# Gating of the convolution branch: work split between the GpSimd and Vector engines, and its semaphores

A Trainium2 kernel in raw Bass, reviewed for correctness before it was run.

## The reference

~~~python
import math
import jax, jax.numpy as jnp
from jax import lax
import numpy as np
D_MODEL = 1024
BATCH = 1
SEQ = 512
DEPTH = 1
DEC_BATCH = 8
DEC_SEQ = 4
PAST_LEN = 1024
PAGE_SIZE = 128
HEAD_DIM = 64
N_HEADS = (D_MODEL // 2) // HEAD_DIM
H_KV = 2
GROUP = N_HEADS // H_KV
CMP_BLOCK = 32
CMP_STRIDE = 16
CMP_HIDDEN = 2 * HEAD_DIM
SEL_BLOCK = 64
TOP_N = 16
WINDOW = 512
D_CONV = D_MODEL // 2
CONV_WIDTH = 3
D_FF = 128 * ((8 * D_MODEL // 3 + 127) // 128)
N_BUCKETS = 32
MAX_DISTANCE = 128
Q_BLOCK = 64
N_SUB = 3
EPS = 1e-6
NEG_INF = -1e9
FORCE_BONUS = 1e3
IN_SIZES = (N_HEADS * HEAD_DIM, 2 * H_KV * HEAD_DIM, 2 * H_KV * HEAD_DIM, 2 * H_KV * HEAD_DIM,
            3 * N_HEADS, D_CONV, D_CONV, D_CONV, 2 * D_MODEL)
IN_WIDTH = sum(IN_SIZES)
kernel_name = "nsa_shortconv_macaron_adaln_step"
def rms_norm(x, g):
    xf = x.astype(jnp.float32)
    y = xf * lax.rsqrt(jnp.mean(xf * xf, axis=-1, keepdims=True) + EPS)
    return (y * g.astype(jnp.float32)).astype(x.dtype)
def modulate(x, g, shift, scale):
    return rms_norm(x, g) * (1 + scale[:, None, :]) + shift[:, None, :]
def swiglu(u, w_gu, w_down):
    gate, val = jnp.split(u @ w_gu, 2, axis=-1)
    return (jax.nn.silu(gate) * val) @ w_down
def masked_softmax(s, mask):
    s = s.astype(jnp.float32)
    m = jnp.max(jnp.where(mask, s, NEG_INF), axis=-1, keepdims=True)
    e = jnp.exp(jnp.where(mask, s - m, NEG_INF))
    return e / jnp.maximum(jnp.sum(e, axis=-1, keepdims=True), 1e-30)
def rel_bucket(dist):
    n = jnp.maximum(dist, 0)
    max_exact = N_BUCKETS // 2
    nf = jnp.maximum(n, 1).astype(jnp.float32)
    large = max_exact + (jnp.log(nf / max_exact) / math.log(MAX_DISTANCE / max_exact)
                         * (N_BUCKETS - max_exact)).astype(jnp.int32)
    return jnp.where(n < max_exact, n, jnp.minimum(large, N_BUCKETS - 1))
def pos_bias(qpos, kpos, rel_bias):
    b = rel_bias[rel_bucket(qpos[:, None] - kpos[None, :])]
    b = b.reshape(b.shape[0], b.shape[1], H_KV, GROUP)
    return jnp.transpose(b, (2, 3, 0, 1)).astype(jnp.float32)
def compress_kv(rows, pe, w1, w2):
    B, L = rows.shape[:2]
    r = CMP_BLOCK // CMP_STRIDE
    n_ch = L // CMP_STRIDE
    n_c = (L - CMP_BLOCK) // CMP_STRIDE + 1
    ch = rows[:, :n_ch * CMP_STRIDE].reshape((B, n_ch, CMP_STRIDE) + rows.shape[2:])
    w1c = w1.reshape(2, r, CMP_STRIDE, HEAD_DIM, CMP_HIDDEN)
    pre = jnp.einsum('cld,clde->ce', pe, w1)[None, None, :, None, :]
    for m in range(r):
        pre = pre + jnp.einsum('bnlcgd,clde->bncge', ch[:, m:m + n_c], w1c[:, m])
    out = jnp.einsum('bncge,ced->bncgd', jax.nn.gelu(pre), w2)
    c_end = jnp.arange(n_c) * CMP_STRIDE + CMP_BLOCK - 1
    return out, c_end
def cmp_to_sel(p, n_sel):
    r_sel = SEL_BLOCK // CMP_STRIDE
    r_cmp = CMP_BLOCK // CMP_STRIDE
    left = r_cmp - 1
    right = r_sel * n_sel + r_cmp - 1 - left - p.shape[-1]
    pp = jnp.pad(p, [(0, 0)] * (p.ndim - 1) + [(left, right)])
    out = None
    for m in range(r_sel):
        for n in range(r_cmp):
            term = pp[..., m + n: m + n + r_sel * (n_sel - 1) + 1: r_sel]
            out = term if out is None else out + term
    return out
def sel_blocks(rows):
    B, L = rows.shape[:2]
    n_sel = -(-L // SEL_BLOCK)
    rows = jnp.pad(rows, ((0, 0), (0, n_sel * SEL_BLOCK - L), (0, 0), (0, 0), (0, 0)))
    return jnp.transpose(rows.reshape(B, n_sel, SEL_BLOCK, 2, H_KV, HEAD_DIM), (0, 4, 1, 2, 3, 5))
def nsa_attend(q, qpos, gates, kv_c, c_end, kv_s_blocks, kv_w, w_pos, rel_bias):
    B, Q = q.shape[:2]
    n_sel = kv_s_blocks.shape[2]
    qg = (q * HEAD_DIM ** -0.5).reshape(B, Q, H_KV, GROUP, HEAD_DIM)
    s_c = jnp.einsum('bqgrd,bngd->bgrqn', qg, kv_c[:, :, 0]) + pos_bias(qpos, c_end, rel_bias)
    p_c = masked_softmax(s_c, c_end[None, :] <= qpos[:, None])
    o_c = jnp.einsum('bgrqn,bngd->bqgrd', p_c, kv_c[:, :, 1])
    p_slc = cmp_to_sel(p_c.sum(axis=2), n_sel)
    blk = jnp.arange(n_sel)[None, :]
    cur = (qpos // SEL_BLOCK)[:, None]
    valid = blk * SEL_BLOCK <= qpos[:, None]
    forced = (blk == 0) | (blk == cur) | (blk == cur - 1)
    score = jnp.where(valid, p_slc + jnp.where(forced, FORCE_BONUS, 0.0), NEG_INF)
    _, idx = lax.top_k(score, min(TOP_N, n_sel))
    bi = jnp.arange(B)[:, None, None, None]
    gi = jnp.arange(H_KV)[None, :, None, None]
    n_keys = idx.shape[-1] * SEL_BLOCK
    sel = kv_s_blocks[bi, gi, idx].reshape(B, H_KV, Q, n_keys, 2, HEAD_DIM)
    k_pos = (idx[..., None] * SEL_BLOCK + jnp.arange(SEL_BLOCK)).reshape(B, H_KV, Q, n_keys)
    table = rel_bias.T.reshape(H_KV, GROUP, N_BUCKETS)
    b_s = jnp.moveaxis(table[gi, :, rel_bucket(qpos[None, None, :, None] - k_pos)], -1, 2)
    s_s = jnp.einsum('bqgrd,bgqkd->bgrqk', qg, sel[..., 0, :]) + b_s.astype(jnp.float32)
    p_s = masked_softmax(s_s, (k_pos <= qpos[None, None, :, None])[:, :, None])
    o_s = jnp.einsum('bgrqk,bgqkd->bqgrd', p_s, sel[..., 1, :])
    dist = qpos[:, None] - w_pos[None, :]
    s_w = jnp.einsum('bqgrd,bkgd->bgrqk', qg, kv_w[:, :, 0]) + pos_bias(qpos, w_pos, rel_bias)
    p_w = masked_softmax(s_w, (w_pos[None, :] >= 0) & (dist >= 0) & (dist < WINDOW))
    o_w = jnp.einsum('bgrqk,bkgd->bqgrd', p_w, kv_w[:, :, 1])
    g = gates.reshape(B, Q, 3, H_KV, GROUP)[..., None]
    o = g[:, :, 0] * o_c + g[:, :, 1] * o_s + g[:, :, 2] * o_w
    return o.reshape(B, Q, N_HEADS * HEAD_DIM).astype(q.dtype)
def nsa_prompt(q, kv_c_rows, kv_s_rows, kv_w_rows, gates, lw, rel_bias):
    B, T = q.shape[:2]
    kv_c, c_end = compress_kv(kv_c_rows, lw['pe_cmp'], lw['w_cmp1'], lw['w_cmp2'])
    kv_s_blocks = sel_blocks(kv_s_rows)
    n_q = T // Q_BLOCK
    band = WINDOW + Q_BLOCK
    w_idx = (jnp.arange(n_q) * Q_BLOCK)[:, None] + jnp.arange(band)[None, :]
    kv_w_pad = jnp.pad(kv_w_rows, ((0, 0), (WINDOW, 0), (0, 0), (0, 0), (0, 0)))
    kv_w_bands = jnp.moveaxis(kv_w_pad[:, w_idx], 1, 0)
    blocks = lambda t: jnp.moveaxis(t.reshape((B, n_q, Q_BLOCK) + t.shape[2:]), 1, 0)
    xs = (blocks(q), jnp.arange(T).reshape(n_q, Q_BLOCK), blocks(gates), kv_w_bands, w_idx - WINDOW)
    o = lax.map(lambda a: nsa_attend(a[0], a[1], a[2], kv_c, c_end, kv_s_blocks, a[3], a[4], rel_bias), xs)
    return jnp.moveaxis(o, 0, 1).reshape(B, T, N_HEADS * HEAD_DIM)
def nsa_sample(q, kv_c_new, kv_s_new, kv_w_new, gates, cache_c, cache_s, win_buf, page_table, lw, rel_bias):
    B, S = q.shape[:2]
    past = page_table.shape[1] * PAGE_SIZE
    gather = lambda pool: pool[page_table].reshape((B, past) + pool.shape[2:]).astype(kv_c_new.dtype)
    kv_c, c_end = compress_kv(jnp.concatenate([gather(cache_c), kv_c_new], axis=1),
                              lw['pe_cmp'], lw['w_cmp1'], lw['w_cmp2'])
    kv_s_blocks = sel_blocks(jnp.concatenate([gather(cache_s), kv_s_new], axis=1))
    kv_w = jnp.concatenate([win_buf.astype(kv_w_new.dtype), kv_w_new], axis=1)
    w_pos = past - win_buf.shape[1] + jnp.arange(kv_w.shape[1])
    qpos = past + jnp.arange(S)
    o = nsa_attend(q, qpos, gates, kv_c, c_end, kv_s_blocks, kv_w, w_pos, rel_bias)
    keep = min(WINDOW, kv_w.shape[1])
    return o, kv_w[:, kv_w.shape[1] - keep:]
def split_projection(u, w_in):
    B, T = u.shape[:2]
    p = u @ w_in
    parts = []
    off = 0
    for size in IN_SIZES:
        parts.append(p[..., off:off + size])
        off += size
    q, kc, ks, kw, gn, ch, cb, cc, mg = parts
    kv = lambda t: t.reshape(B, T, 2, H_KV, HEAD_DIM)
    return (q.reshape(B, T, N_HEADS, HEAD_DIM), kv(kc), kv(ks), kv(kw),
            jax.nn.sigmoid(gn).reshape(B, T, 3, N_HEADS), ch, cb, cc,
            jax.nn.sigmoid(mg).reshape(B, T, 2, D_MODEL))
def short_conv(h, gate_b, gate_c, w_conv, buf):
    T = h.shape[1]
    full = jnp.concatenate([buf.astype(h.dtype), gate_c * h], axis=1)
    out = w_conv[0] * full[:, 0:T]
    for k in range(1, CONV_WIDTH):
        out = out + w_conv[k] * full[:, k:k + T]
    return gate_b * out, full[:, T:]
def token_mixer(u, lw, rel_bias, past):
    B, T = u.shape[:2]
    q, kv_c, kv_s, kv_w, g_nsa, h_cv, b_cv, c_cv, g_merge = split_projection(u, lw['w_in'])
    if past is None:
        o_nsa = nsa_prompt(q, kv_c, kv_s, kv_w, g_nsa, lw, rel_bias)
        keep = min(WINDOW, T)
        win_new = kv_w[:, T - keep:]
        conv_buf = jnp.zeros((B, CONV_WIDTH - 1, D_CONV), u.dtype)
    else:
        cache_c, cache_s, win_buf, conv_buf, page_table = past
        o_nsa, win_new = nsa_sample(q, kv_c, kv_s, kv_w, g_nsa, cache_c, cache_s, win_buf, page_table, lw, rel_bias)
    y_cv, conv_new = short_conv(h_cv, b_cv, c_cv, lw['w_conv'], conv_buf)
    merged = g_merge[:, :, 0] * (o_nsa @ lw['w_nsa_out']) + g_merge[:, :, 1] * (y_cv @ lw['w_conv_out'])
    return merged @ lw['w_out'], (kv_c, kv_s, win_new, conv_new)
def decoder_layer(x, c, lw, rel_bias, past):
    B = x.shape[0]
    mod = (jax.nn.silu(c) @ lw['w_ada'] + lw['b_ada']).reshape(B, N_SUB, 3, D_MODEL)
    gn = lw['g_norm']
    h = x + 0.5 * mod[:, 0, 2][:, None] * swiglu(modulate(x, gn[0], mod[:, 0, 0], mod[:, 0, 1]),
                                                 lw['w_ffn1_gu'], lw['w_ffn1_down'])
    mix, state = token_mixer(modulate(h, gn[1], mod[:, 1, 0], mod[:, 1, 1]), lw, rel_bias, past)
    h = h + mod[:, 1, 2][:, None] * mix
    h = h + 0.5 * mod[:, 2, 2][:, None] * swiglu(modulate(h, gn[2], mod[:, 2, 0], mod[:, 2, 1]),
                                                 lw['w_ffn2_gu'], lw['w_ffn2_down'])
    return h, state
def setup_inputs(seed: int = 0) -> dict:
    key = jax.random.key(seed)
    ks = iter(jax.random.split(key, 32))
    nrm = lambda shape, scale: jax.random.normal(next(ks), shape, jnp.float32) * scale
    n_pages = PAST_LEN // PAGE_SIZE
    n_used = DEC_BATCH * n_pages
    n_phys = n_used + max(1, n_used // 4)
    win_buf = min(WINDOW, PAST_LEN)
    kv_row = (2, H_KV, HEAD_DIM)
    inputs = {
        "x_prompt": nrm((BATCH, SEQ, D_MODEL), 1.0),
        "x_sample": nrm((DEC_BATCH, DEC_SEQ, D_MODEL), 1.0),
        "cache_kv_cmp": nrm((DEPTH, n_phys, PAGE_SIZE) + kv_row, 1.0),
        "cache_kv_sel": nrm((DEPTH, n_phys, PAGE_SIZE) + kv_row, 1.0),
        "state_kv_win": nrm((DEPTH, DEC_BATCH, win_buf) + kv_row, 1.0),
        "state_conv": nrm((DEPTH, DEC_BATCH, CONV_WIDTH - 1, D_CONV), 1.0),
        "page_table": jax.random.permutation(next(ks), n_phys)[:n_used].reshape(DEC_BATCH, n_pages).astype(jnp.int32),
        "c_prompt": nrm((BATCH, D_MODEL), 1.0),
        "c_sample": nrm((DEC_BATCH, D_MODEL), 1.0),
        "w_ada": nrm((DEPTH, D_MODEL, N_SUB * 3 * D_MODEL), 0.5 * D_MODEL ** -0.5),
        "b_ada": nrm((DEPTH, N_SUB * 3 * D_MODEL), 0.02),
        "g_norm": 1.0 + nrm((DEPTH, N_SUB, D_MODEL), 0.05),
        "w_ffn1_gu": nrm((DEPTH, D_MODEL, 2 * D_FF), D_MODEL ** -0.5),
        "w_ffn1_down": nrm((DEPTH, D_FF, D_MODEL), D_FF ** -0.5),
        "w_ffn2_gu": nrm((DEPTH, D_MODEL, 2 * D_FF), D_MODEL ** -0.5),
        "w_ffn2_down": nrm((DEPTH, D_FF, D_MODEL), D_FF ** -0.5),
        "w_in": nrm((DEPTH, D_MODEL, IN_WIDTH), D_MODEL ** -0.5),
        "w_cmp1": nrm((DEPTH, 2, CMP_BLOCK, HEAD_DIM, CMP_HIDDEN), (CMP_BLOCK * HEAD_DIM) ** -0.5),
        "w_cmp2": nrm((DEPTH, 2, CMP_HIDDEN, HEAD_DIM), CMP_HIDDEN ** -0.5),
        "pe_cmp": nrm((DEPTH, 2, CMP_BLOCK, HEAD_DIM), 0.1),
        "w_conv": nrm((DEPTH, CONV_WIDTH, D_CONV), CONV_WIDTH ** -0.5),
        "w_nsa_out": nrm((DEPTH, N_HEADS * HEAD_DIM, D_MODEL), (N_HEADS * HEAD_DIM) ** -0.5),
        "w_conv_out": nrm((DEPTH, D_CONV, D_MODEL), D_CONV ** -0.5),
        "w_out": nrm((DEPTH, D_MODEL, D_MODEL), D_MODEL ** -0.5),
        "rel_bias": nrm((N_BUCKETS, N_HEADS), 0.5),
        "g_final": 1.0 + nrm((D_MODEL,), 0.05),
    }
    return inputs
def reference(x_prompt, x_sample, cache_kv_cmp, cache_kv_sel, state_kv_win, state_conv, page_table,
              c_prompt, c_sample, w_ada, b_ada, g_norm, w_ffn1_gu, w_ffn1_down, w_ffn2_gu, w_ffn2_down,
              w_in, w_cmp1, w_cmp2, pe_cmp, w_conv, w_nsa_out, w_conv_out, w_out, rel_bias, g_final):
    hp, hs = x_prompt, x_sample
    st_p, st_s = [], []
    for l in range(DEPTH):
        lw = dict(w_ada=w_ada[l], b_ada=b_ada[l], g_norm=g_norm[l], w_ffn1_gu=w_ffn1_gu[l],
                  w_ffn1_down=w_ffn1_down[l], w_ffn2_gu=w_ffn2_gu[l], w_ffn2_down=w_ffn2_down[l],
                  w_in=w_in[l], w_cmp1=w_cmp1[l], w_cmp2=w_cmp2[l], pe_cmp=pe_cmp[l], w_conv=w_conv[l],
                  w_nsa_out=w_nsa_out[l], w_conv_out=w_conv_out[l], w_out=w_out[l])
        hp, sp = decoder_layer(hp, c_prompt, lw, rel_bias, None)
        hs, ss = decoder_layer(hs, c_sample, lw, rel_bias,
                               (cache_kv_cmp[l], cache_kv_sel[l], state_kv_win[l], state_conv[l], page_table))
        st_p.append(sp)
        st_s.append(ss)
    y_prompt = rms_norm(hp, g_final)
    y_sample = rms_norm(hs, g_final)
    kv_cmp_p = jnp.stack([s[0] for s in st_p])
    kv_sel_p = jnp.stack([s[1] for s in st_p])
    kv_win_p = jnp.stack([s[2] for s in st_p])
    conv_p = jnp.stack([s[3] for s in st_p])
    kv_cmp_s = jnp.stack([s[0] for s in st_s])
    kv_sel_s = jnp.stack([s[1] for s in st_s])
    kv_win_s = jnp.stack([s[2] for s in st_s])
    conv_s = jnp.stack([s[3] for s in st_s])
    return (y_prompt, y_sample, kv_cmp_p, kv_sel_p, kv_win_p, conv_p, kv_cmp_s, kv_sel_s, kv_win_s, conv_s)
_drawn_inputs = setup_inputs
def setup_inputs(seed=0):
    import zlib
    import numpy as np
    out = dict(_drawn_inputs(seed))
    spreads = {}
    factors = {'cache_kv_cmp': 7.028, 'cache_kv_sel': 8.0, 'pe_cmp': 8.0, 'rel_bias': 5.191}
    for name, (base, spread) in spreads.items():
        noise = np.random.default_rng([zlib.crc32(name.encode()), seed]).standard_normal(out[name].shape)
        drawn = base * np.exp(spread * noise) if base else spread * noise
        out[name] = __import__('jax').numpy.asarray(drawn.astype(out[name].dtype))
    for name, factor in factors.items():
        out[name] = (out[name] * factor).astype(out[name].dtype)
    return out
~~~

## The kernel before

This version passed the check below.

Parts that the change does not touch are left out, as marked.

~~~python
from contextlib import ExitStack
import numpy as np
import concourse.bass as bass
from concourse import mybir
F32 = mybir.dt.float32
F32R = mybir.dt.float32r
I32 = mybir.dt.int32
ALU = mybir.AluOpType
ACT = mybir.ActivationFunctionType
AX = mybir.AxisListType
P = 128
D = 1024
KD = D // P
TP, NB, SQ = 512, 8, 4
TS = NB * SQ
T = TP + TS
HT = T // 2
PA = TP - HT
DFF = 2816
KF = DFF // P
HD, NH, GQ = 64, 8, 4
PAST, PAGE = 1024, 128
NPG = PAST // PAGE
NPHYS = 80
WIN = 512
NC = 63
NCP = 31
NSEL = 14
DC = 512
KC = DC // P
NMOD = 9
EPS = 1e-6
NEG = -1e9
LA = 1155
LW = WIN + SQ - 1
SEL_W = PAST + TS
WIN_W = WIN + TS
RAWS, SPLITS = 4, 2
ADAS = 2
NADA = 16
ADA_LATE = 4 * NADA
ADA_GROUPS, ADA_MID, ADA_LAST = 3, 3, 4
ADA_RING = 4
ADA_UNIT, TURN_UNIT = 8, 17
END_SUM = 6
END_TILES = [(0, 2), (2, 4), (4, 6), (6, 7), (7, 8)]
END_LATE = 3
NPAIR, PLAIN = KF, 2
STEPS = NPAIR - PLAIN
A11, A12, A22, S1, S2, S3, S4 = range(7)
SETS = {"B11": 0, "T1": 1, "T3": 2, "B21": 3, "B12": 4, "T2": 5, "T4": 6, "B22": 7}
RIGHT = {A11: "B11", A12: "B21", A22: "T4", S1: "T1", S2: "T2", S3: "T3", S4: "B22"}
PASS_BANK = {A11: 0, S2: 0, S3: 0, A22: 0, A12: 1, S1: 2, S4: 2}
MADE = ["T1", "T2", "T4", "T3"]
ORDER = [(0, j) for j in (A11, S1, S2, A12, S3)]
# ... lines 56 to 58 left out
ROUND_AT = {f + 3: [f] for f in range(6)}
ROUND_AT.update({16: [6, 7], 17: [8, 9], 18: [10, 11], 19: [12], 21: [13, 14, 15]})
GAIN_PAIR = 18
DOWN_K = [(0, 6), (6, 6), (12, 5), (17, 5)]
OFF_Q, OFF_KV, OFF_GN, OFF_H, OFF_B, OFF_C, OFF_MG = 0, 512, 1280, 1304, 1816, 2328, 2840
U_GU1 = 0
U_DN1 = U_GU1 + 2 * KF
U_WIN = U_DN1 + 4 * KD
U_CO = U_WIN + 23
U_MG = U_CO + KD
U_NSA = U_MG + 2 * KD
U_OUT = U_NSA + KD
U_GU2 = U_OUT + KD
U_DN2 = U_GU2 + 2 * KF
U_END = U_DN2 + 4 * KD
O_GU1 = 0
O_DN1 = O_GU1 + 2 * KF
O_WIN = O_DN1 + KD
O_CO = O_WIN + 23
O_NSA = O_CO + KD
O_OUT = O_NSA + KD
O_GU2 = O_OUT + KD
O_DN2 = O_GU2 + 2 * KF
PAIRS = (U_GU1, U_WIN, U_CO)
# ... lines 83 to 87 left out
WIN_BLOCK = [0, 1, 2, 3, 10, 4, 5, 6, 7, 8, 9] + list(range(11, 23))
N_GATE, N_KV = 4, 5
CONV_S = KC * NB * SQ
CONV_END = CONV_S + KC * 2
C_ID, C_J, C_M, C_X, C_JI, C_VAL, C_SUM, C_END = 0, 128, 256, 384, 448, 462, 463, 472
V_BADA, V_G, V_GF, V_WC, V_PE, V_END = 0, 72, 96, 104, 116, 148
V_PAD = V_END + 32
S_SEL, S_WIN, S_CMP, S_END = 0, SEL_W, SEL_W + WIN_W, SEL_W + WIN_W + NC
S_PARTS = [(S_CMP, S_END), (S_WIN, S_CMP), (S_SEL, S_WIN)]
def build(nc, d):
    with ExitStack() as ctx:
        def sb(stack, name, shape, dt=F32):
            return stack.enter_context(nc.sbuf_tensor(name, shape, dt))
        def sem(name):
            return ctx.enter_context(nc.semaphore(name))
# ... lines 103 to 127 left out
        mB_last = sb(ctx, "mB_last", [P, T])
        sgB = sb(ctx, "sgB", [P, 2, T])
        smod = sb(ctx, "smod", [P, 4, TS])
        cst = sb(ctx, "cst", [P, C_END])
# ... lines 132 to 209 left out
        S = sb(sr0, "S", [P, 4, 4, P])
# ... lines 211 to 213 left out
        X = sb(sr, "X", [P, 8, 2, 4, HT], F32R)
# ... lines 215 to 275 left out
        PS = ctx.enter_context(nc.psum_tensor("PS", [P, 8, 512], F32))
# ... lines 277 to 301 left out
        PE_BANK, CMP_BANK = 6, 6
        NORM_TILE = [0, P, 2 * P, 3 * P, T - P]
# ... lines 304 to 347 left out
        def wait_used(e, ug, n, i, j):
            if j == S4:
                e.wait_ge(unit_used, ug + 2 * (PLAIN + i) + 2)
            else:
                done = ORDER[:ORDER.index((i, j)) + 1]
                e.wait_ge(st_used, 6 * STEPS * n + sum(x != S4 for _, x in done))
        def mB(m):
            return mB_last[:, :] if m == KD - 1 else mB_first[:, m, :]
        def f(ap):
            return ap.bitcast(F32)
        STEPS_AT = ((0, 1, 4), (2, 3), (5, 6, 7))
        LAST_PAGES_AT = (2, 3, 5, 6)
# ... lines 360 to 376 left out
        x_sum = sem("x_sum")
        cond_in = sem("cond_in")
        ada_in = [sem(f"ada_in{i}") for i in range(ADAS)]
        ada_tile_in = [sem(f"ada_tile_in{k}") for k in range(KD)]
        ada_used = sem("ada_used")
        f_ready = sem("f_ready")
        f_copied = sem("f_copied")
        csil_zero = sem("csil_zero")
        csil_ready = sem("csil_ready")
        part_copied = sem("part_copied")
        ada_turned = sem("ada_turned")
        ada_copied = sem("ada_copied")
        mods_ready = sem("mods_ready")
        cond4_in = sem("cond4_in")
        csil4_zero = sem("csil4_zero")
        csil4_ready = sem("csil4_ready")
        pad_zero = sem("pad_zero")
        pe_part = sem("pe_part")
        pe_kept = sem("pe_kept")
        pe_ready = sem("pe_ready")
        pe_copied = sem("pe_copied")
        pre_ready = sem("pre_ready")
        hid_ready = sem("hid_ready")
        w1_summed = sem("w1_summed")
        next_made = sem("next_made")
        folded = sem("folded")
        taps_copied = sem("taps_copied")
        taps_added = sem("taps_added")
        cmp_ready = sem("cmp_ready")
        cmp_copied = sem("cmp_copied")
        raw_in = [sem(f"raw_in{i}") for i in range(RAWS)]
        hi_ready = sem("hi_ready")
        lo_ready = sem("lo_ready")
        unit_used = sem("unit_used")
        pair_half = sem("pair_half")
        st_hi = sem("st_hi")
        st_lo = sem("st_lo")
        st_used = sem("st_used")
        st_copied = sem("st_copied")
        st_ev = sem("st_ev")
        s_ready = sem("s_ready")
        t_made = sem("t_made")
        t_hi = sem("t_hi")
        t_lo = sem("t_lo")
        hi_half = sem("hi_half")
        lo_half = sem("lo_half")
        psum_free = sem("psum_free")
        silu_ready = sem("silu_ready")
        hid_hi = sem("hid_hi")
        hid_lo = sem("hid_lo")
        h_ready = sem("h_ready")
        sq_ready = sem("sq_ready")
        sq_last = sem("sq_last")
        ssq_ready = sem("ssq_ready")
        ssum_ready = sem("ssum_ready")
        ms_ready = sem("ms_ready")
        root_ready = sem("root_ready")
        rinv_ready = sem("rinv_ready")
        diag_ready = sem("diag_ready")
        spread_ready = sem("spread_ready")
        nt_ready = sem("nt_ready")
        nt_mod = sem("nt_mod")
        ns_part = sem("ns_part")
        ns_mod = sem("ns_mod")
        u_hi = sem("u_hi")
        u_lo = sem("u_lo")
        out_done = sem("out_done")
        sig_ready = sem("sig_ready")
        grev_ready = sem("grev_ready")
        conv_in = sem("conv_in")
        conv_set = sem("conv_set")
        conv_packed = sem("conv_packed")
        y_hi = sem("y_hi")
        y_lo = sem("y_lo")
        kv_out = sem("kv_out")
        gate_free = sem("gate_free")
        gated = sem("gated")
        mb_ready = sem("mb_ready")
        dchain = sem("dchain")
        gate_out = sem("gate_out")
        gate_in = sem("gate_in")
        compp_in = sem("compp_in")
        gv_ready = sem("gv_ready")
        gv_copied = sem("gv_copied")
        chp_ready = sem("chp_ready")
        prep_ready = sem("prep_ready")
        hidp_ready = sem("hidp_ready")
        cmpp_ready = sem("cmpp_ready")
        cmpp_copied = sem("cmpp_copied")
        att_bias_in = sem("att_bias_in")
        toepg_in = sem("toepg_in")
        valid_turned = sem("valid_turned")
        kv_in = [sem(f"kv_in{i}") for i in range(3)]
        v_used = sem("v_used")
        qb_ready = sem("qb_ready")
        s_work = sem("s_work")
        s_free = sem("s_free")
        s_exp = sem("s_exp")
        s_prob = sem("s_prob")
        s_sum = sem("s_sum")
        s_out = sem("s_out")
        s_max = sem("s_max")
        so_hi = sem("so_hi")
        so_lo = sem("so_lo")
        p_scores = sem("p_scores")
        p_evac = sem("p_evac")
        p_max = sem("p_max")
        p_exp = sem("p_exp")
        p_prob = sem("p_prob")
        p_tr = sem("p_tr")
        p_trc = sem("p_trc")
        p_pv = sem("p_pv")
        po_hi = sem("po_hi")
        po_lo = sem("po_lo")
        m_ready = sem("m_ready")
        m_hi = sem("m_hi")
        m_lo = sem("m_lo")
        y_out_ready = sem("y_out_ready")
        y_out_sent = sem("y_out_sent")
        win_sent = sem("win_sent")
        block = ctx.enter_context(nc.Block())
        def sample_o(o, g, hb, q):
            t0 = TP + 16 * hb
            return o[64 * g:64 * g + 64, :, t0:t0 + 16].rearrange("p r (b q) -> p q r b", q=SQ)[:, q]
        def sample_psum(g, hb, q):
            src = PS[64 * g:64 * g + 64, S_BANK, 0:P].rearrange("p (b h q) -> p q h b", b=4, h=NH)
            return src[:, SQ - 1 - q, 4 * g:4 * g + 4]
        def turned_bank(q):
            return PREP_BANK if q % 2 else S_BANK
        def prompt_psum():
            return PS[:, PV_BANK, :].rearrange("p (r q) -> p r q", r=GQ)[:, :, ::-1]
        def turned(s):
            return PS[:, 2 * s:2 * s + 2, 0:HT][:, ::-1, ::-1]
        def tile_at(i):
            return slice(T - P * i - P, T - P * i)
        def samples_at(q):
            return slice(TS - 1 - q, None, -SQ)
        KV_IN = [16 * 4, 16 * 16, 16 * 16]
        S_BANK, S_ITEMS = 7, 9
        PREP_BANK, PV_BANK, GATE_SLOT = 6, 7, 2
        TURN_BANK = (3, 6)
        S_MASK = 10
        SAMPLE_AT = {10 + k: [(0, k)] for k in range(8)}
        SAMPLE_AT[14].append((0, S_MASK))
        SAMPLE_AT.update({19: [(0, 8)], 20: [(0, 9)]})
        SAMPLE_AT.update({21 + k: [(1, k)] for k in range(5)})
        SAMPLE_AT.update({26: [(1, S_MASK)], 27: [(1, 5)], 29: [(1, 6)], 30: [(1, 7)]})
        JOBS = [(i, br, rp) for i in (0, 3, 2, 1) for br in range(3) for rp in range(2)]
        def closes(j):
            return JOBS[j][1] == 2 and JOBS[j][2] == 1
        def outputs(j):
            return sum(closes(x) for x in range(j + 1))
        def head(j, s):
# ... lines 530 to 539 left out
        GATE_DONE = {}
        step_ = 2 * KD
        for j_ in range(len(JOBS)):
            for part_, n_ in enumerate(fills(j_)):
                step_ += n_
                if step_ % KD == 0:
                    GATE_DONE[j_, part_] = step_ // KD - 1
        def short(j):
            return nkeys(*JOBS[j][:2]) <= 256
        SLOT, SLOT_HEAD = [0], []
# ... lines 550 to 562 left out
        def _(sp_):
# ... lines 564 to 641 left out
            L = LA + LW
# ... lines 643 to 732 left out
            for m in range(KD):
                load(U_NSA + m, d["w_no"][m])
                if m == 5:
                    e.wait_ge(p_pv, TR0[-1])
                    e.dma_start(cs4[:, :, :], d["cT"]).then_inc(cond4_in, 16)
                if m > 4:
                    ada4_load(m - 5)
            for m in range(KD):
                load(U_OUT + m, d["w_out"][m])
                if m < 5:
                    if m == 4:
                        e.wait_ge(m_lo, KD)
                    ada4_load(3 + m)
            ffn_loads(d["w_gu2"], d["w_dn2"], U_GU2, U_DN2)
            for a in range(2):
                for x, (k0, k1) in enumerate(END_TILES):
                    e.wait_ge(y_out_ready, len(END_TILES) * a + x + 1)
                    e.dma_start(d["yT"][k0:k1, :, HT * a:HT * a + HT].rearrange("k p t -> p k t"),
                                h[:, k0:k1, HT * a:HT * a + HT]).then_inc(y_out_sent, 16)
            e.wait_ge(y_out_sent, 16 * 2 * len(END_TILES))
            e.wait_ge(out_done, 2 * 16)
            e.wait_ge(kv_out, 6 * 16)
            e.wait_ge(win_sent, 16 * KD)
            e.wait_ge(gate_in, 24 * 16)
        @block.gpsimd
        def _(e):
            e.memset(csil[:, :, :], 0.0).then_inc(csil_zero, 1)
            e.memset(vec[:, V_END:V_PAD], 0.0).then_inc(pad_zero, 1)
            e.memset(ones[:, :], 1.0)
            def weight_sums():
                for c, w, landed in ((0, w1_0, comp_in), (1, w1_1, comp1_in)):
                    e.wait_ge(landed, 16)
                    e.tensor_tensor(w1_sum[:, c], w[:, 0:8, :], w[:, 8:16, :], ALU.add).then_inc(w1_summed, 1)
            def add_taps(p):
                e.wait_ge(taps_copied, p)
                e.tensor_tensor(taps[:, 0:2, :], taps[:, 0:2, :], taps[:, 2:3, :].broadcast_to([P, 2, P]), ALU.add
                                ).then_inc(taps_added, 1)
            def sum_squares(n):
                e.memset(ssq[:, :], 0.0).then_inc(ssq_ready, 1)
                if n == 0:
                    e.wait_ge(x_in[0], 16)
                    for k in range(4):
                        e.wait_ge(ssq_ready, 1 + k)
                        e.tensor_tensor(sq[:, :], h[:, k, :], h[:, k, :], ALU.mult).then_inc(sq_ready, 1 if k < 3 else 4)
                        e.wait_ge(sq_ready, 1 + k)
                        e.tensor_tensor(ssq[:, :], ssq[:, :], sq[:, :], ALU.add).then_inc(ssq_ready, 1 if k < 3 else 4)
                        if k == 1:
                            add_taps(1)
                    return
                with e.Fori(0, KD - 3 if n == 2 else KD - 1) as k:
                    if n:
                        e.wait_ge(h_ready, (0, 0, KD, 2 * KD + 2)[n] + 1 + k)
                    e.wait_ge(ssq_ready, 8 * n + (n == 3) + 1 + k)
                    e.tensor_tensor(sq[:, :], h[:, bass.ds(k, 1), :].rearrange("p o t -> p (o t)"),
                                    h[:, bass.ds(k, 1), :].rearrange("p o t -> p (o t)"), ALU.mult).then_inc(sq_ready, 1)
                    e.wait_ge(sq_ready, 7 * n + (n == 3) + 1 + k)
                    e.tensor_tensor(ssq[:, :], ssq[:, :], sq[:, :], ALU.add).then_inc(ssq_ready, 1)
                if n == 2:
                    e.wait_ge(sq_ready, 20)
                    e.tensor_tensor(ssq[:, :], ssq[:, :], sq[:, :], ALU.add).then_inc(ssq_ready, 1)
                    for a in range(2):
                        e.wait_ge(sq_ready, 21 + a)
                        e.tensor_tensor(ssq[:, side(a)], ssq[:, side(a)], sq[:, side(a)], ALU.add).then_inc(ssq_ready, 1)
            def modulate_samples(n):
                for k in range(KD):
                    c = 8 * n + k
                    t3 = normed(n, k)[:, TP:T].rearrange("p (b q) -> p b q", b=NB)
                    s3 = smod[:, k % 4, :].rearrange("p (b q) -> p b q", b=NB)
                    gain = mods[:, 24 * n + 8 + k, 1:NMOD].unsqueeze(2).broadcast_to([P, NB, SQ])
                    shift = mods[:, 24 * n + k, 1:NMOD].unsqueeze(2).broadcast_to([P, NB, SQ])
                    e.wait_ge(nt_ready, c + (KD if n == 2 else 0) + 1)
                    e.tensor_tensor(s3, t3, gain, ALU.mult).then_inc(ns_part, 1)
                    e.wait_ge(ns_part, c + 1)
                    e.tensor_tensor(t3, s3, shift, ALU.add).then_inc(ns_mod, 1)
            for n in range(4):
                if n == 2:
                    for m in range(KD):
                        e.wait_ge(gate_free, m + 1)
                        e.wait_ge(psum_free, O_CO + m + 1)
                        e.tensor_tensor(sgB[:, m % 2, :], sgB[:, m % 2, :], mB(m), ALU.mult).then_inc(gated, 1)
                        e.wait_ge(gated, m + 1)
                        e.tensor_tensor(mB(m), mB(m), sgB[:, m % 2, :], ALU.add).then_inc(mb_ready, 1)
                    e.wait_ge(mb_ready, KD)
                    e.wait_ge(p_pv, TR0[-1])
                    e.memset(csil4[:, :, :], 0.0).then_inc(csil4_zero, 1)
                    for m in range(KD - 2):
                        e.wait_ge(psum_free, O_NSA + m + 1)
                        e.tensor_tensor(work(m), work(m), mB(m), ALU.add).then_inc(m_ready, 1)
                if n > 0:
                    e.wait_ge(ssum_ready, n + (n == 3))
                else:
                    weight_sums()
                sum_squares(n)
                if n == 0:
                    for p in range(2, 6):
                        add_taps(p)
                if n == 3:
                    e.wait_ge(ssq_ready, 8 * n + 9)
                    e.wait_ge(sq_last, 5)
                    e.tensor_tensor(ssq[:, 0:HT], ssq[:, 0:HT], rinv[:, 0:HT], ALU.add).then_inc(end_added, 1)
                if n < 3:
                    e.wait_ge(mods_ready, n + 1)
                    modulate_samples(n)
                if n == 0:
                    for p in range(6, 8):
                        add_taps(p)
                if n == 1:
                    e.wait_ge(psum_free, O_WIN + 22)
                    e.tensor_copy(conv_st[:, 0:CONV_S].rearrange("p (c b q) -> p c b q", c=KC, b=NB),
                                  fulls[:, :, :, 2:2 + SQ]).then_inc(conv_packed, 1)
                    e.tensor_copy(conv_st[:, CONV_S:CONV_END].rearrange("p (c j) -> p c j", c=KC),
                                  fullp[:, :, TP:TP + 2]).then_inc(conv_packed, 1)
        @block.scalar
        def _(e):
            e.dma_start(cs[:, :, :], d["cT"]).then_inc(cond_in, 16)
            e.dma_start(oneh[:, :], d["oneh"]).then_inc(bias_in, 16)
            e.dma_start(relx[:, :], d["relx"]).then_inc(bias_in, 16)
            def ada0_load(k):
                e.dma_start(ada0[:, k, :, :], d["w_ada"][0:4, :, k, :].rearrange("l p n -> p l n")
                            ).then_inc(ada_tile_in[k], 16)
            page_regs_a = [e.alloc_register(f"page_a{j}") for j in range(NPG)]
            def second_pages(t):
                j0 = 16 * t + NPG
                e.load(page_regs_a, ptab[0:1, j0:j0 + NPG])
                for j in range(NPG):
                    r = e.snap(page_regs_a[j], min_val=0, max_val=NPHYS - 1)
                    e.dma_start(cache_rows(t)[:, NPG + j].rearrange("p a b c n -> p (a b c n)"),
                                d["cmp_pages"][bass.ds(r, 1)].rearrange("o p n -> (o p) n")
                                ).then_inc(ch_third_in if t == 3 else ch_second_in, 16)
            e.wait_ge(ptab_in, 16)
            second_pages(0)
            e.dma_start(vec[:, 0:V_END], d["vec"]).then_inc(vec_in, 16)
            e.dma_start(cst[:, :], d["cst"]).then_inc(consts_in, 16)
            e.dma_start(w2[:, :, :], d["w2"]).then_inc(w2_in, 16)
            e.wait_ge(cond_in, 16)
            e.wait_ge(csil_zero, 1)
            e.activation(csil[:, :, 0:NMOD], cs[:, :, :], ACT.Silu).then_inc(csil_ready, 1)
            def position_bias():
                e.wait_ge(pe_part, 1)
                e.activation(part0[:, 0:2 * P], PS[:, PE_BANK, 0:2 * P], ACT.Copy).then_inc(pe_kept, 1)
                e.wait_ge(pe_ready, 1)
                e.activation(peb[:, :], PS[:, PE_BANK, 2 * P:2 * P + 2], ACT.Copy).then_inc(pe_copied, 1)
            def cache_hidden(p):
                t, c = divmod(p, 2)
                if p == 0:
                    e.wait_ge(pe_copied, 1)
                elif t:
                    e.wait_ge(cmp_ready, t)
                e.wait_ge(pre_ready, p + 1)
                if p == 0:
                    pre = PS[:, 4, 1:257].rearrange("p (g b n) -> p g b n", g=2, b=2)
                    for g in range(2):
                        ins = e.activation(hid[:, c, g, :, 0:NC], pre[:, g, :, 0:NC],
                                           ACT.Gelu_apprx_tanh, bias=peb[:, c:c + 1])
                    ins.then_inc(hid_ready, 1)
                    return
                e.wait_ge(hid_ready, p)
                e.activation(taps[:, :, :].rearrange("p s n -> p (s n)"), PS[:, 4 + p % 2, 0:3 * P], ACT.Copy
                             ).then_inc(taps_copied, 1)
                if p in (1, 3):
                    second_pages((p + 3) // 2)
                if p == 1:
# ... lines 895 to 1223 left out
            def gate(x):
                e.wait_ge(unit_used, U_MG + x + 1)
                if x < KD:
                    if x >= 2:
                        e.wait_ge(mb_ready, x - 1)
                    dst = sgB[:, x % 2, :]
                else:
                    dst = sgA[:, x - KD, :]
                e.activation(halves(dst), out2(GATE_SLOT), ACT.Tanh, scale=0.5).then_inc(gate_free, 1)
                split(U_MG + x + 2)
            def p_exp_head(j, r):
# ... lines 1235 to 1251 left out
            def gate_at(j, place):
                if (j, place) in GATE_DONE:
                    gate(GATE_DONE[j, place])
            gate(0)
            s_summed(1)
# ... lines 1257 to 1300 left out
        def _(e):
# ... lines 1302 to 1920 left out
                    br = n - 10
                    e.wait_ge(gv_ready, br + 1)
                    e.tensor_copy(vn[:, br, 0:4, :], PS[:, PREP_BANK, :].rearrange("p (t c) -> p t c", t=4)
                                  ).then_inc(gv_copied, 1)
                elif n == 13:
                    e.wait_ge(cmpp_ready, 1)
                    e.tensor_copy(kcp[:, :], PS[:, PREP_BANK, 2 * P:2 * P + NCP])
                    e.tensor_copy(vcp[:, :], PS[0:NCP, PREP_BANK, 3 * P:4 * P]).then_inc(cmpp_copied, 1)
                elif n == 15:
                    e.wait_ge(gv_ready, 3)
                    e.tensor_copy(vn[0:TS, :, 4, :], PS[0:TS, PREP_BANK, 0:2 * P].rearrange("p (b c) -> p b c", b=2))
                    e.tensor_copy(gq[:, :, :], PS[:, PREP_BANK, 2 * P:2 * P + 96].rearrange("p (t c) -> p t c", t=4)
                                  ).then_inc(gv_copied, 1)
                for step in SAMPLE_AT.get(n, []):
                    s_step(*step)
                if n:
                    lo(U_WIN + n + 2)
                else:
                    lo_second(U_WIN + 2)
                if n >= 11:
                    ct, what = divmod(n - 11, 3)
                    if what == 1:
                        e.wait_ge(psum_free, O_WIN + n + 1)
                        taps(ct)
                    elif what == 2:
                        e.wait_ge(y_hi, ct + 1)
                        e.tensor_tensor(yl[:, ct, :], tmp[:, 1, :], f(yh[:, ct, :]), ALU.subtract).then_inc(y_lo, 1)
            lo_first(U_CO + 2)
            for m in range(KD):
                e.wait_ge(unit_used, U_CO + m + 1)
                if m == 0:
                    e.wait_ge(kv_out, 6 * 16)
                    e.wait_ge(conv_packed, 2)
                e.tensor_copy(halves(mB(m)), out2((23 + m) % 3)).then_inc(psum_free, 1)
                if m:
                    lo(U_CO + m + 2)
                else:
                    lo_second(U_CO + 2)
                for step in SAMPLE_AT.get(23 + m, []):
                    s_step(*step)
            def p_add(j):
                i, br, _ = JOBS[j]
                n = nkeys(i, br)
                if j >= 3:
                    e.wait_ge(p_tr, TR0[j - 2])
                if j == 0:
                    e.wait_ge(toepg_in, 32)
                for s in range(GQ):
                    g, r = head(j, s)
                    e.wait_ge(p_scores, GQ * j + (GQ if short(j) else s + 1))
                    e.tensor_tensor_reduce(sp[j % 3][:, s, 0:n], score_psum(j, s),
                                           toep_g[g][:, r, toep_cols(i, br)],
                                           1.0, -3e38, ALU.add, ALU.max, stp[:, j % 3, 2, s:s + 1]).then_inc(p_evac, 1)
                e.wait_ge(p_evac, GQ * (j + 1))
                e.tensor_scalar(stp[:, j % 3, 0, :], stp[:, j % 3, 2, :], -1.0, None, ALU.mult).then_inc(p_max, 1)
            def p_scale(j):
                i, br, rp = JOBS[j]
                n = nkeys(i, br)
                s = stp[:, j % 3]
                gates = gq[:, i, 8 * br:8 * br + 8].rearrange("p (g a b) -> p a b g", g=2, a=2)[:, rp]
                e.wait_ge(p_exp, GQ * (j + 1))
                chain(e.tensor_scalar(s[:, 3, :], s[:, 1, :], 1e-30, None, ALU.max))
                chain(e.reciprocal(s[:, 4, :], s[:, 3, :]))
                chain(e.tensor_tensor(s[:, 5, :].rearrange("p (b g) -> p b g", b=2),
                                      s[:, 4, :].rearrange("p (b g) -> p b g", b=2), gates, ALU.mult))
                if br == 0 and i == 0:
                    e.wait_ge(valid_turned, 1)
                    chain(e.tensor_scalar(s[:, 5, :], s[:, 5, :], cst[:, C_VAL:C_VAL + 1], None, ALU.mult))
                for r in range(GQ):
                    e.tensor_scalar(sp[j % 3][:, r, 0:n], sp[j % 3][:, r, 0:n], s[:, 5, r:r + 1], None,
                                    ALU.mult).then_inc(p_prob, 1)
            def p_output(j):
                i = JOBS[j][0]
                e.wait_ge(po_hi, outputs(j))
                e.tensor_tensor(ol[:, :, P * i:P * i + P], prompt_psum(), f(oh[:, :, P * i:P * i + P]), ALU.subtract
                                ).then_inc(po_lo, 1)
            p_add(0)
            lo(U_MG + 2)
            s_output(1)
            for j in range(len(JOBS)):
                if j + 1 < len(JOBS):
                    p_add(j + 1)
                p_scale(j)
                if j == 0:
                    lo(U_MG + 3)
                elif closes(j - 1):
                    p_output(j - 1)
                for part_ in range(len(fills(j - 1)) if j else 0):
                    if (j - 1, part_) in GATE_DONE:
                        lo(U_MG + GATE_DONE[j - 1, part_] + 2)
            p_output(len(JOBS) - 1)
            lo(U_NSA + 1)
            def merged_lo(m):
                e.wait_ge(m_hi, m + 1)
                e.tensor_tensor(ml[:, m, :], work(m), f(mh[:, m, :]), ALU.subtract).then_inc(m_lo, 1)
            for m in range(KD):
                if m < KD - 1:
                    lo(U_NSA + m + 2)
                e.wait_ge(unit_used, U_NSA + m + 1)
                if m >= 4:
                    e.wait_ge(m_lo, m - 3)
                e.scalar_tensor_tensor(out=halves(work(m)), in0=halves(sgA[:, m, :]), scalar=1.0, in1=out2(m % 4),
                                       op0=ALU.add, op1=ALU.mult).then_inc(psum_free, 1)
                if m >= KD - 2:
                    e.wait_ge(psum_free, O_NSA + m + 1)
                    e.wait_ge(m_ready, m)
                    e.tensor_tensor(work(m), work(m), mB(m), ALU.add).then_inc(m_ready, 1)
                if m > 1:
                    merged_lo(m - 2)
            merged_lo(KD - 2)
            merged_lo(KD - 1)
            lo(U_OUT + 1)
            for m in range(KD - 2):
                lo(U_OUT + m + 2)
                e.wait_ge(unit_used, U_OUT + m + 1)
                residual(m, 0, 24 + 16, m % 4, O_OUT, KD)
            norm_halves()
            keep_part(ADA_LAST)
            gate_units(U_GU2, U_DN2, O_GU2, 1, 2)
            e.wait_ge(mods_ready, 4)
            down(U_DN2, O_DN2, 48 + 16, 2 * KD + 2)
            end_norm(O_DN2, 48 + 16)
        @block.tensor
        def _(e):
            mm = e.matmul
            e.wait_ge(bias_in, 32)
            for c in range(4):
                a, b = 512 * c, min(512 * c + 512, LA + LW)
                if c >= 2:
                    e.wait_ge(f_copied, c - 1)
                mm(PS[0:NH, 2 + c % 2, 0:b - a], relx[:, :], oneh[:, a:b], start=True, stop=True).then_inc(f_ready, 1)
            def position_bias():
                e.wait_ge(comp1_in, 16)
                e.wait_ge(pad_zero, 1)
                e.wait_ge(vec_in, 16)
                for c in range(2):
                    for kt in range(16):
                        q = kt % 4
                        ins = mm(PS[32 * q:32 * q + 32, PE_BANK, P * c:P * c + P],
                                 vec[:, V_PE + 16 * c + kt:V_PE + 16 * c + kt + 32], (w1_0, w1_1)[c][:, kt, :],
                                 start=kt < 4, stop=kt >= 12, skip_group_check=True)
                ins.then_inc(pe_part, 1)
            def position_total():
                e.wait_ge(pe_kept, 1)
                for c in range(2):
                    ins = mm(PS[:, PE_BANK, 2 * P + c:2 * P + c + 1], part0[:, P * c:P * c + P], cst[:, C_SUM:C_SUM + 1],
                             start=True, stop=True)
                ins.then_inc(pe_ready, 1)
            def compress(p, products=range(24)):
                t, c = divmod(p, 2)
                if products[0] == 0:
                    e.wait_ge(w1_summed, c + 1)
                    e.wait_ge(folded, p)
                    if p >= 2:
                        e.wait_ge(hid_ready, p - 1)
                w1 = (w1_0, w1_1)[c]
                for x in products:
                    kind, lp = divmod(x, 8)
                    rows = cache_rows(t)[:, :, lp, c, :, :]
                    w, moving, slot = ((w1_sum[:, c, lp, :], rows[:, :, :, 1:8:2], 2),
                                       (w1[:, lp, :], rows[:, :, :, 0:8:2], 0),
                                       (w1[:, 8 + lp, :], next_rows(t)[:, :, lp, c, :, :], 1))[kind]
                    ins = mm(PS[:, 4 + p % 2, P * slot:P * slot + P].rearrange("p (g j n) -> p g j n", g=2, n=4),
                             w, moving.rearrange("p j g n -> p g j n"),
                             start=(x == 0), stop=(x == 23), skip_group_check=True)
                if products[-1] == 23:
                    ins.then_inc(pre_ready, 1)
            def compress_first():
                e.wait_ge(comp_in, 16)
                for b in range(2):
                    js = slice(NPG * b, NPG * b + NPG)
                    if b == 0:
                        e.wait_ge(ch_in[0], 16 * NPG)
                    else:
                        e.wait_ge(ch_second_in, 16 * NPG)
                    for x in range(16):
                        m, lp = divmod(x, 8)
                        ins = mm(PS[:, 4, 1 - m:257 - m].rearrange("p (g j n) -> p g j n", g=2, n=8)[:, :, js],
                                 w1_0[:, 8 * m + lp, :],
                                 cache_rows(0)[:, js, lp, 0, :, :].rearrange("p j g n -> p g j n"),
                                 start=(x == 0), stop=(x == 15), skip_group_check=True)
                ins.then_inc(pre_ready, 1)
            def compressed(t):
# ... lines 2104 to 2543 left out
            for m in range(KD):
                if m > 1:
                    e.wait_ge(psum_free, O_CO + m - 2)
                    unit(U_CO + m, (23 + m) % 3, tiles(yh), tiles(yl), 0, True, True)
                elif m == 0:
                    e.wait_ge(psum_free, O_CO - 1)
                    two_units(U_CO, (23 % 3, 24 % 3), tiles(yh), tiles(yl), (y_lo, 0))
                for step in SAMPLE_AT.get(23 + m, []):
                    s_step(*step)
            chunk = [0]
            def fill(n):
                for _ in range(n):
                    x, k = divmod(chunk[0], KD)
                    chunk[0] += 1
                    if k == 0:
                        e.wait_ge(lo_ready, U_MG + x + 1)
                        if x:
                            e.wait_ge(gate_free, x)
                        else:
                            e.wait_ge(psum_free, O_CO + KD - 1)
                    o = out2(GATE_SLOT)
                    for w, u in ((wh, uh2), (wh, ul2), (wl, uh2)):
# ... lines 2566 to 2609 left out
            s_step(1, 8)
            e.wait_ge(psum_free, O_CO + KD)
            for s in range(GQ):
                p_score(0, s)
# ... lines 2614 to 2618 left out
            for j in range(len(JOBS)):
                more = j + 2 < len(JOBS)
                if more:
                    for s in range(GQ if short(j + 2) else 3):
                        p_score(j + 2, s)
                for part_, n in enumerate(fills(j)):
                    trs = range(TR0[j] + 2 * part_, min(TR0[j] + 2 * part_ + 2, TR0[j + 1]))
                    for tr in trs:
                        p_turn(j, tr)
                    last = j == len(JOBS) - 1
                    fill(n // 2 if last else n)
                    if part_ == 0 and more and not short(j + 2):
                        p_score(j + 2, 3)
                    for tr in trs:
# ... lines 2633 to 2637 left out
            for m in range(KD):
                if m == GATE_SLOT:
                    e.wait_ge(gate_free, 2 * KD)
                elif m >= 4:
                    e.wait_ge(psum_free, O_NSA + m - 3)
# ... lines 2643 to 2673 left out
_OUTS = {
# ... lines 2675 to 2677 left out
_SCRATCH = {"F": (NH, LA + LW), "toep": (P, NH, 512), "gscr": (24, TS)}
# ... lines 2679 to 2736 left out
def _program(nc, arrays):
    d = {}
    for name, a in arrays.items():
        d[name] = nc.dram_tensor("in_" + name, a.shape, mybir.dt.from_np(a.dtype), kind="ExternalInput").ap()
    for name, shape in _OUTS.items():
        d[name] = nc.dram_tensor("out_" + name, shape, F32, kind="ExternalOutput").ap()
    for name, shape in _SCRATCH.items():
        d[name] = nc.dram_tensor("scr_" + name, shape, F32, kind="Internal").ap()
# ... lines 2745 to 2755 left out
~~~

## The change

The convolution branch `mB(m)` must be multiplied by one plus the tanh gate before it joins the attention branch. The work moves from two GpSimd instructions per tile, a product and a sum, to one Vector `scalar_tensor_tensor` computing `(sgB + 1) * mB` in place. Each call follows the `lo` split that already depends on the same gate step, so Vector should see almost no new waiting. GpSimd keeps only the `csil4` clear and the first six merge additions, and the semaphore `gated` disappears.

~~~diff
--- before.py
+++ after.py
@@ -449,9 +449,8 @@
         y_hi = sem("y_hi")
         y_lo = sem("y_lo")
         kv_out = sem("kv_out")
         gate_free = sem("gate_free")
-        gated = sem("gated")
         mb_ready = sem("mb_ready")
         dchain = sem("dchain")
         gate_out = sem("gate_out")
         gate_in = sem("gate_in")
@@ -805,17 +804,11 @@
                     e.wait_ge(ns_part, c + 1)
                     e.tensor_tensor(t3, s3, shift, ALU.add).then_inc(ns_mod, 1)
             for n in range(4):
                 if n == 2:
-                    for m in range(KD):
-                        e.wait_ge(gate_free, m + 1)
-                        e.wait_ge(psum_free, O_CO + m + 1)
-                        e.tensor_tensor(sgB[:, m % 2, :], sgB[:, m % 2, :], mB(m), ALU.mult).then_inc(gated, 1)
-                        e.wait_ge(gated, m + 1)
-                        e.tensor_tensor(mB(m), mB(m), sgB[:, m % 2, :], ALU.add).then_inc(mb_ready, 1)
-                    e.wait_ge(mb_ready, KD)
                     e.wait_ge(p_pv, TR0[-1])
                     e.memset(csil4[:, :, :], 0.0).then_inc(csil4_zero, 1)
+                    e.wait_ge(mb_ready, KD)
                     for m in range(KD - 2):
                         e.wait_ge(psum_free, O_NSA + m + 1)
                         e.tensor_tensor(work(m), work(m), mB(m), ALU.add).then_inc(m_ready, 1)
                 if n > 0:
@@ -1993,22 +1986,31 @@
                 i = JOBS[j][0]
                 e.wait_ge(po_hi, outputs(j))
                 e.tensor_tensor(ol[:, :, P * i:P * i + P], prompt_psum(), f(oh[:, :, P * i:P * i + P]), ALU.subtract
                                 ).then_inc(po_lo, 1)
+            def branch_gated(m):
+                e.wait_ge(gate_free, m + 1)
+                e.wait_ge(psum_free, O_CO + m + 1)
+                e.scalar_tensor_tensor(out=mB(m), in0=sgB[:, m % 2, :], scalar=1.0, in1=mB(m),
+                                       op0=ALU.add, op1=ALU.mult).then_inc(mb_ready, 1)
             p_add(0)
             lo(U_MG + 2)
+            branch_gated(0)
             s_output(1)
             for j in range(len(JOBS)):
                 if j + 1 < len(JOBS):
                     p_add(j + 1)
                 p_scale(j)
                 if j == 0:
                     lo(U_MG + 3)
+                    branch_gated(1)
                 elif closes(j - 1):
                     p_output(j - 1)
                 for part_ in range(len(fills(j - 1)) if j else 0):
                     if (j - 1, part_) in GATE_DONE:
                         lo(U_MG + GATE_DONE[j - 1, part_] + 2)
+                        if GATE_DONE[j - 1, part_] < KD:
+                            branch_gated(GATE_DONE[j - 1, part_])
             p_output(len(JOBS) - 1)
             lo(U_NSA + 1)
             def merged_lo(m):
                 e.wait_ge(m_hi, m + 1)
@@ -2023,8 +2025,9 @@
                                        op0=ALU.add, op1=ALU.mult).then_inc(psum_free, 1)
                 if m >= KD - 2:
                     e.wait_ge(psum_free, O_NSA + m + 1)
                     e.wait_ge(m_ready, m)
+                    e.wait_ge(mb_ready, KD)
                     e.tensor_tensor(work(m), work(m), mB(m), ALU.add).then_inc(m_ready, 1)
                 if m > 1:
                     merged_lo(m - 2)
             merged_lo(KD - 2)
~~~

## The check

The check is the build for the chip, then a run in the instruction-level simulator with its race detector on. The run must end, and the outputs must be finite and agree with the reference within bounds. The ways it can end:

A. it passes
B. a data race: two accesses to the same memory (SBUF, PSUM or DRAM) that nothing orders, a PSUM bank conflict among them
C. a semaphore race: a wait that different increments can meet, or an increment or clear that is not ordered with a wait and can change what the wait sees
D. deadlock or hang: instructions wait on each other for ever, whether the build finds the cycle, the simulator stops, or the run times out
E. NaN or inf turns up in an output or on the way
F. wrong values: finite, but they differ from the reference by more than the check allows
G. a read of memory that was never written or still holds another tile's data, or an access out of bounds
H. the build refuses the kernel: no space, an operand or instruction that the hardware rules do not allow, or a check of the builder such as low-precision accumulation
I. the chip stops the program with an error

## The review, before the run

The change moves the only reader of `sgB` and the only in-place writer of `mB` to another engine. Cyclic waits are therefore the first risk, followed by lost ordering.

**Deadlock, Scalar against Vector.** `gate(x)` for 2 <= x < 8 waits `mb_ready >= x - 1`, which `branch_gated(x - 2)` now supplies.
- `gate(x)` first waits `unit_used >= U_MG + x + 1`. PE reaches that only after `e.wait_ge(lo_ready, U_MG + x + 1)`, so `lo(U_MG + x)` has run.
- In all three call sites `lo(U_MG + g + 2)` stands directly before `branch_gated(g)`. With g = x - 2, the needed instruction is the next one on Vector.
- `branch_gated(g)` waits `gate_free >= g + 1`. `gate(g)` issues its Tanh before `split(U_MG + g + 2)`, and the preceding `lo` subtracts the result of that split. The wait is nearly met on arrival.
- Its other wait, `psum_free >= O_CO + g + 1`, counts Vector copies that are earlier in Vector's own program.

No cycle remains for g = 0 (before `s_output(1)`), g = 1 (j = 0) or g = 2..7 (the loop).

**Counts.** `GATE_DONE` starts at step 16, so its first entry is gate 2. Gates 0 and 1 have explicit calls. Gate 7 completes at chunk 64 of 128. Vector's loop covers `fills(0)` to `fills(22)`, and only the final gate is left to the separate `lo(U_NSA + 1)`, where U_NSA + 1 = U_MG + 17. The guard `< KD` gives exactly eight calls in order, so `mb_ready` ends at 8 = KD. All eight increments come from one engine, so no wait can be met by a wrong increment. `gate_free` still rises only on Scalar, to 16.

**sgB, two slots.** Scalar writes slot m % 2, and Vector reads it after `gate_free >= m + 1`. `gate(m + 2)` overwrites it only after `mb_ready >= m + 1`, the completion of that read. Gates 8 and above write `sgA`, so slots 0 and 1 are not reused after m = 6 and 7.

**mB.** Vector fills it from PSUM with a `psum_free` increment, then reads it in `branch_gated`. The Trainium skill's VectorE page says program order alone does not make a same-engine read-after-write safe. The explicit `psum_free` wait covers this one. GpSimd reads tiles 0..5 after `e.wait_ge(mb_ready, KD)`. Vector reads tiles 6 and 7 after its own new `e.wait_ge(mb_ready, KD)`. Previously `m_ready` carried that order, so the added line is needed and present.

**GpSimd ordering lost.** The memset of `csil4` no longer follows an `mb_ready` wait and keeps only `p_pv >= TR0[-1]`. This is the place that deserves the least trust, because the allocation of `csil4` is not shown.
- The old wait gave it gates 0..7 and the `O_CO` copies. PE waits `psum_free >= O_CO + KD` before its first score, and `gate_free` before later fills, so the last `p_pv` carries both.
- The `sgB` reads and `mB` writes of call 7 precede `lo(U_MG + 10)` on Vector. `sgB` and `mB_last` sit in the outer `ctx`, and `mB` is still live here, so overlap with `csil4` is not plausible.
- In the other direction, GpSimd's last earlier work is the `conv_st` packing. Vector already waits for it with `conv_packed, 2`, so nobody needed `mb_ready` to learn of it.

**Operands.** All three are `[P, T]` SBUF views starting at partition 0, with an immediate scalar. The keyword form matches the existing `sgA` instruction. The output equals `in1` element for element, so working in place is safe. No PSUM operand is involved, so no bank conflict is added.

**Numerics.** `mB * tanh + mB` becomes `(tanh + 1) * mB`. The two differ by fp32 rounding of about 1e-7 relative to `mB`, and the result is downstream of the block selection.

**Removed semaphore.** No shown line still names `gated`.

Chances: A 93%, B 2%, C 1%, D 2%, E 0.3%, F 0.7%, G 0.3%, H 0.5%, I 0.2%.

Forecast: A

## The result

The version passed the check. It also gave the right result on a Trainium2 chip.

## Which parts matter

Each of these was run through the same check:

- the change without its part at lines 453 to 453 (from `gated = sem("gated")`) of the kernel before: passed the check

## Why

The version passed the check and gave the right result on a Trainium2 chip. The part runs settle one small point: with `gated = sem("gated")` left declared, the change also passes, so deleting the name is inert. Everything below is read from the code, and each slip named is not run.

**Scalar and Vector wait on each other, but without a cycle.** On Scalar, `gate(x)` for 2 <= x < 8 runs `e.wait_ge(unit_used, U_MG + x + 1)` and then `e.wait_ge(mb_ready, x - 1)`.
- PE finishes that unit only after `e.wait_ge(lo_ready, U_MG + x + 1)`, that is, after `lo(U_MG + x)` on Vector.
- On Vector, `branch_gated(g)` stands directly after `lo(U_MG + g + 2)`. For g = x - 2 it is the next call, and its `gate_free` wait needs only `gate(x - 2)`, which is earlier on Scalar.

A slip would be to collect the eight calls after the job loop. Scalar would stop at `gate(2)`, and Vector would stop inside the loop at a wait that Scalar work from there on must meet, such as the `lo` that needs the split behind that Tanh, or `e.wait_ge(p_exp, GQ * (j + 1))` in `p_scale`.

**Eight calls, in order.** The calls for 0 and 1 are explicit. `GATE_DONE` starts from `step_ = 2 * KD` = 16, so its first possible entry is at 24, which is gate 2. Gate 7 ends at chunk 64 of 128, well inside the loop. `if GATE_DONE[j - 1, part_] < KD:` stops the calls at gate 7, so `mb_ready` ends at 8 = `KD`. Without that guard, `branch_gated(8)` would ask for `mB(8)`, and there are only `KD` = 8 tiles.

**`sgB` has two slots.** Scalar writes slot `m % 2`. Vector reads it after `e.wait_ge(gate_free, m + 1)` and increments `mb_ready` when the read ends. `gate(m + 2)` waits for that increment before it overwrites the slot. An increment raised before the read would let the next Tanh overwrite the slot early.

**`mB` is read and written in place.** `branch_gated` waits `psum_free >= O_CO + m + 1`, the completion of the copy out of PSUM. Without that wait the order would still be carried through PE: it waits `psum_free >= O_CO + KD` before its first `p_score`, and `p_add(0)`, which stands before `branch_gated(0)` on Vector, waits on `p_scores`.

**The merge.** GpSimd runs `e.wait_ge(mb_ready, KD)` before its six additions. For tiles 6 and 7, Vector waits `m_ready >= m`. The first six increments of `m_ready` are GpSimd's, raised after that same wait, so tiles 6 and 7 are ordered even without Vector's new `e.wait_ge(mb_ready, KD)`. That line repeats an order already present. Dropping GpSimd's wait as well would leave no wait for `mb_ready` to reach 8: `gate(7)` asks only for 6.

**`csil4`.** Its memset keeps `e.wait_ge(p_pv, TR0[-1])`. The last `p_pv` follows PE work that already waited for the `O_CO` copies. GpSimd no longer touches `sgB` and does not write `mB`.

**Numbers.** `sgB * mB + mB` and `(sgB + 1) * mB` are the same expression up to fp32 rounding, and the bounds accepted the difference.

The evidence does not show which of the retained waits are necessary, since none was removed in a run. It gives no timing. The bodies of `lo`, `split` and `fills` are among the left-out lines, so the claim that `branch_gated` hardly waits is an inference.

## On a chip

The stated chip run gave the right result, so the order and the rounding hold there at least once. The Trainium skill's VectorE page says that the second of two consecutive Vector instructions with no semaphore between them can read stale data. Here other Vector instructions stand between the copy and the in-place product, and the copy's completion is waited for both by the explicit `psum_free` wait and through the scores that `p_add(0)` waits for. Nothing shown says whether the move made the kernel faster.

## The review in hindsight

The forecast of A was right. The deciding step was the placement argument: `lo(U_MG + g + 2)` stands directly before `branch_gated(g)` at all three sites, and PE cannot finish the unit that `gate(g + 2)` waits for before that `lo`. Together with the count to eight, it rules out a cycle among Scalar, Vector and PE.

One step is wrong: "Previously `m_ready` carried that order, so the added line is needed and present." In the new version GpSimd still runs `e.wait_ge(mb_ready, KD)` before any `m_ready` increment, and Vector's `e.wait_ge(m_ready, m)` with m = 6 or 7 needs all six of GpSimd's. The order is therefore still carried, and the added wait is harmless repetition. Following who raises the first six increments would have shown it. The forecast did not depend on this.

The least-trusted place, the `csil4` memset, proved sound. The remark on its allocation was fair, since that line is left out.

## What to carry to other kernels

When work moves to another engine, find each wait on the semaphore it raises and place the new producer in its engine's code order against everything that waiter later feeds. A place directly behind an instruction the waiter's chain already needs is a good candidate, but the producer's own waits must be traced too, since they can close a cycle. For a same-engine read-after-write on Vector, look for a completion wait, since the Trainium skill's VectorE page says program order alone is not enough. Before calling a wait necessary, check whether another semaphore already carries the same order.
